# A change to a kernel

A Trainium2 kernel in Tile. Each change is traced through the code before it is run; then its result is given, and at the end why.

## The inputs

From the reference program:

~~~python
D_MODEL = 1024
BATCH = 1
SEQ = 512
DEPTH = 2
GRID_W = 64
CTX_LEN = 256
HEAD_DIM = 64
BRANCH_WIDTH = D_MODEL // 2
FOURIER_GROUP_DIM = 64
FOURIER_GROUPS = BRANCH_WIDTH // FOURIER_GROUP_DIM
CONV_WIDTH = BRANCH_WIDTH
CONV_KERNEL = 31
GQA_Q_HEADS = BRANCH_WIDTH // HEAD_DIM
GQA_GROUP = 4
GQA_KV_HEADS = GQA_Q_HEADS // GQA_GROUP
DIFF_QK_DIM = HEAD_DIM
DIFF_V_DIM = 2 * HEAD_DIM
DIFF_HEADS = BRANCH_WIDTH // DIFF_V_DIM
N_BRANCH = 4
FFN_HIDDEN = -(-8 * D_MODEL // (3 * 256)) * 256
ROPE_BASE = 10000.0
AXIS_ROT_DIM = HEAD_DIM // 2
Q_BLOCK = 128
EPS = 1e-6
LN_EPS = 1e-5
_IN_SIZES = (BRANCH_WIDTH,
             2 * CONV_WIDTH,
             GQA_Q_HEADS * HEAD_DIM,
             GQA_KV_HEADS * HEAD_DIM,
             GQA_KV_HEADS * HEAD_DIM,
             DIFF_HEADS * 2 * DIFF_QK_DIM,
             DIFF_HEADS * 2 * DIFF_QK_DIM,
             DIFF_HEADS * DIFF_V_DIM,
             N_BRANCH * D_MODEL)
IN_COLS = sum(_IN_SIZES)
~~~

The reference program's inputs, by name, type and shape:

~~~text
x: float32 [1, 512, 1024]
c: float32 [1, 1024]
ctx: float32 [1, 256, 1024]
c_ctx: float32 [1024]
w_ada: float32 [2, 1024, 6144]
b_ada: float32 [2, 6144]
norm_mix: float32 [2, 1024]
w_in: float32 [2, 1024, 7936]
w_four: float32 [2, 512, 1024]
conv_w: float32 [2, 31, 512]
conv_b: float32 [2, 512]
conv_ln_g: float32 [2, 512]
conv_ln_b: float32 [2, 512]
w_conv: float32 [2, 512, 1024]
q_norm: float32 [2, 64]
k_norm: float32 [2, 64]
w_gqa: float32 [2, 512, 1024]
lam_q1: float32 [2, 64]
lam_k1: float32 [2, 64]
lam_q2: float32 [2, 64]
lam_k2: float32 [2, 64]
diff_norm: float32 [2, 128]
w_diff: float32 [2, 512, 1024]
w_out: float32 [2, 1024, 1024]
norm_ffn: float32 [2, 1024]
w_ffn1: float32 [2, 1024, 2816]
w_ffn3: float32 [2, 1024, 2816]
w_ffn2: float32 [2, 2816, 1024]
final_norm: float32 [1024]
~~~

## The kernel

This version passes the check below. Parts that the changes do not touch are left out, as marked.

~~~python
import math
from contextlib import ExitStack
import numpy as np
import concourse.bass as bass
import concourse.tile as tile
from concourse import mybir
from concourse.masks import make_identity
from concourse._compat import with_exitstack
F32 = mybir.dt.float32
F32R = mybir.dt.float32r
AF = mybir.ActivationFunctionType
ALU = mybir.AluOpType
AX = mybir.AxisListType
PSUM = bass.MemoryType.PSUM
DRAM = bass.MemoryType.DRAM
P = 128
D = 1024
NC_ = D // P
X = 512
CT = 256
NTOK = X + CT
DEPTH = 2
FF = 2816
NF = FF // P
KT = 31
EPS = 1e-6
LN_EPS = 1e-5
UB = X + KT - 1 + CT + KT - 1
AB = UB - (KT - 1)
CO = X + KT - 1
OFF_F, OFF_C, OFF_GQ, OFF_GK, OFF_GV, OFF_DQ, OFF_DK, OFF_DV, OFF_G = (
    0, 512, 1536, 2048, 2176, 2304, 2816, 3328, 3840)
def segs(lo, hi):
    out = []
    if lo < X:
        out.append((lo, min(hi, X), 0))
    if hi > X:
        out.append((max(lo, X), hi, 1))
    return out
@with_exitstack
def block_kernel(ctx: ExitStack, tc: tile.TileContext, x, c, ctx_in, c_ctx, w_ada, b_ada, norm_mix, w_in,
# ... lines 42 to 45 left out
    cp = ctx.enter_context(tc.tile_pool(name="cp", bufs=1))
    hp = ctx.enter_context(tc.tile_pool(name="hp", bufs=1))
    accp = ctx.enter_context(tc.tile_pool(name="accp", bufs=8))
    wp = ctx.enter_context(tc.tile_pool(name="wp", bufs=4))
    tp = ctx.enter_context(tc.tile_pool(name="tp", bufs=3))
    smp = ctx.enter_context(tc.tile_pool(name="smp", bufs=6))
    dp = ctx.enter_context(tc.tile_pool(name="dp", bufs=1, space=DRAM))
    def ttile(n=512, name="t"):
        t = tp.tile([P, 512], F32, tag="t", name=name)
        return t[:, :n]
    ident = cp.tile([P, P], F32, name="ident")
    make_identity(nc, ident)
    ones2 = cp.tile([P, 2], F32, name="ones2")
    nc.vector.memset(ones2, 1.0)
    half2 = cp.tile([P, 2], F32, name="half2")
# ... lines 61 to 63 left out
    mean1 = cp.tile([P, 1], F32, name="mean1")
    nc.vector.memset(mean1, 1.0 / 512)
    mhalf = cp.tile([P, 16], F32, name="mhalf")
    nc.vector.memset(mhalf, -0.5)
    cosT = cp.tile([P, X], F32, name="cosT")
    sinT = cp.tile([P, X], F32, name="sinT")
    cols = cp.tile([P, 4, P], F32, name="cols")
    sil = cp.tile([P, NC_, 32], F32, name="sil")
    neglam = cp.tile([P, DEPTH], F32, name="neglam")
    xd = dp.tile([NC_, P, NTOK], F32, name="xd")
    C_BADA, C_NM, C_NF = 0, 96, 112
    mods = {}
    def col(g, i):
        return cols[:, g, i:i + 1]
    psx = ctx.enter_context(ExitStack())
    def ada_steps(l, b, ptile, wtile):
        pa = ptile()
        for k in range(NC_):
            for j in range(4):
                w = wtile()
                c0 = b * 2048 + j * 512
                nc.sync.dma_start(w, w_ada[l, k * P:(k + 1) * P, c0:c0 + 512])
                nc.tensor.matmul(pa[32 * j:32 * j + 32, :512], lhsT=sil[:, k, :], rhs=w,
                                 start=(k == 0), stop=(k == NC_ - 1), tile_position=(0, 32 * j))
            yield
        row = ttile(name="adarow")
        nc.vector.tensor_copy(row, pa[:, :512])
        pt = ptile()
        for q in range(4):
            nc.tensor.transpose(pt[:, q * P:(q + 1) * P], row[:, q * P:(q + 1) * P], ident)
        if b == 0:
            mods[l] = cp.tile([P, 48, 2], F32, tag=f"mod{l}", name=f"mod{l}")
        m = mods[l]
        src = pt[:, :512].rearrange("p (q j r) -> p j q r", q=4, j=4, r=32)[:, :, :, 0:2]
        nc.vector.tensor_copy(m[:, b * 16:(b + 1) * 16, :].rearrange("p (j q) r -> p j q r", j=4), src)
        for r in range(2):
            nc.vector.tensor_add(m[:, b * 16:(b + 1) * 16, r], m[:, b * 16:(b + 1) * 16, r],
                                 cols[:, 0, C_BADA + 48 * l + 16 * b:C_BADA + 48 * l + 16 * (b + 1)])
        def fold(o, cn):
            for r in range(2):
                nc.vector.tensor_scalar(m[:, o:o + 8, r], m[:, o:o + 8, r], 1.0, None, op0=ALU.add)
                nc.vector.tensor_mul(m[:, o:o + 8, r], m[:, o:o + 8, r], cols[:, 0, cn + 8 * l:cn + 8 * l + 8])
        if b == 0:
            fold(8, C_NM)
        if b == 1:
            nc.vector.tensor_scalar(m[:, 16:24, :], m[:, 16:24, :], 0.5, None, op0=ALU.mult)
        if b == 2:
            fold(32, C_NF)
        yield
    xT = []
    with ExitStack() as st:
        ip = st.enter_context(tc.tile_pool(name="ip", bufs=1, reuse_waits="tile"))
        ps = st.enter_context(tc.tile_pool(name="ips", bufs=8, space=PSUM, reuse_waits="tile"))
        rows = [ip.tile([P, P], F32, name=f"rows{g}") for g in range(4)]
# ... lines 118 to 134 left out
        xrow = ip.tile([P, 6, D], F32, name="xrow")
        nc.scalar.dma_start(xrow[:, 0:4], x.rearrange("o (t p) d -> p (o t) d", p=P))
        nc.scalar.dma_start(xrow[:, 4:6], ctx_in.rearrange("o (t p) d -> p (o t) d", p=P))
        for g in (3, 0, 1, 2):
            pc = ps.tile([P, 512], F32, tag="T", name="pc")
# ... lines 140 to 142 left out
        th = smp.tile([P, 16], F32, tag="sil", name="th")
# ... lines 144 to 152 left out
        for cch in range(NC_):
            xc = accp.tile([P, NTOK], F32, tag="acc", name="xT")
            for lo, hi in ((0, 384), (384, 768)):
                pt = ps.tile([P, 512], F32, tag="T", name="ptx")
# ... lines 157 to 160 left out
        for _ in ada_steps(0, 0, lambda: ps.tile([P, 512], F32, tag="T", name="pa"), lambda: ip.tile([P, 512], F32, tag="wada", name="wada", bufs=16)):
# ... lines 162 to 164 left out
        lamv = ip.tile([P, 4, DEPTH, 64], F32, name="lamv")
        for i, v in enumerate((lam_q1, lam_k1, lam_q2, lam_k2)):
            nc.scalar.dma_start(lamv[:, i], v.unsqueeze(0).to_broadcast([P, DEPTH, 64]))
        lq = ip.tile([P, 2, DEPTH, 64], F32, name="lq")
        ls = ip.tile([P, 2, DEPTH], F32, name="ls")
# ... lines 170 to 177 left out
    def rstd(stat, n, scale, eps, name="r"):
        v = smp.tile([P, 16], F32, tag="var", name="var")
        nc.vector.tensor_scalar(v[:, :n], stat, scale, eps, op0=ALU.mult, op1=ALU.add)
        r = smp.tile([P, 16], F32, tag="rst", name=name)
        nc.gpsimd.tensor_tensor(r[:, :n], v[:, :n], mhalf[:, :n], op=ALU.pow)
        return r
    def norm_range(bank, xs, h, mod, oA, oB, lo, hi):
        nt = (hi - lo) // P
        acc = ttile(hi - lo, "nacc")
# ... lines 187 to 193 left out
        pst = bank()
# ... lines 195 to 200 left out
        for k in range(NC_):
            hn = ttile(hi - lo, "hn")
            nc.vector.tensor_mul(hn, xs[k][:, lo:hi], pb[:, :hi - lo])
            for a, b, rr in segs(lo, hi):
                nc.vector.tensor_scalar(hn[:, a - lo:b - lo], hn[:, a - lo:b - lo], mod[:, oA + k, rr:rr + 1],
                                        mod[:, oB + k, rr:rr + 1], op0=ALU.mult, op1=ALU.add)
            nc.scalar.copy(h[:, 0, k, lo:hi], hn)
            nc.vector.tensor_sub(h[:, 1, k, lo:hi], hn, h[:, 0, k, lo:hi])
    def wsplit(st, n):
        wh = wp.tile([P, 4, P], F32R, tag="wh", name="wh")
        nc.scalar.copy(wh[:, :n], st[:, :n])
        wl = wp.tile([P, 4, P], F32R, tag="wl", name="wl")
        nc.vector.tensor_sub(wl[:, :n], st[:, :n], wh[:, :n])
        return [(wh[:, i], wl[:, i]) for i in range(n)]
    def wload(W, r0, c0, nk):
        res = []
        for kb in range(0, nk, 4):
            n = min(4, nk - kb)
            s = wp.tile([P, 4, P], F32, tag="ws", name="ws", bufs=3)
            nc.sync.dma_start(s[:, :n], W[r0 + kb * P:r0 + (kb + n) * P, c0:c0 + P].rearrange("(c p) n -> p c n", p=P))
            res += wsplit(s, n)
        return res
    def wload_pair(W, j):
        res = []
        for kb in range(0, NC_, 4):
            s = wp.tile([P, 4, P], F32, tag="ws", name="ws", bufs=3)
            for a in range(2):
                c0 = OFF_GQ + 64 * (j + 4 * a)
                nc.sync.dma_start(s[:, :, 64 * a:64 * a + 64],
                                  W[kb * P:(kb + 4) * P, c0:c0 + 64].rearrange("(c p) n -> p c n", p=P))
            res += wsplit(s, 4)
        return res
    def wload_gqa(W, c0):
        s = wp.tile([P, 4, P], F32, tag="ws", name="ws", bufs=3)
        for a in range(2):
            nc.sync.dma_start(s[64 * a:64 * a + 64],
                              W[256 * a:256 * a + 256, c0:c0 + P].rearrange("(c p) n -> p c n", p=64))
        return wsplit(s, 4)
    def mm3(o, ws, xh, xl):
        n = len(ws)
        for k in range(n):
            wh, wl = ws[k]
            nc.tensor.matmul(o, lhsT=wh, rhs=xh(k), start=(k == 0), stop=False)
            nc.tensor.matmul(o, lhsT=wh, rhs=xl(k), start=False, stop=False)
            nc.tensor.matmul(o, lhsT=wl, rhs=xh(k), start=False, stop=(k == n - 1))
    for l in range(DEPTH):
        last = l == DEPTH - 1
        NT = X if last else NTOK
        nqt = NT // P
        halves = [(0, X)] if last else [(0, 384), (384, 768)]
        kvh = [(0, 384), (384, 768)]
        mod = mods[l]
        cw = 1 + l
        with ExitStack() as st:
            sp = st.enter_context(tc.tile_pool(name="sp", bufs=10, reuse_waits="tile"))
            pp = st.enter_context(tc.tile_pool(name="pp", bufs=1, space=PSUM, reuse_waits="tile"))
            def stile(shape, dt=F32, name="s"):
                n = 1
                for d in shape:
                    n *= d
                t = sp.tile([P, 2 * NTOK], dt, tag="s", name=name)
                v = t[:, :n]
                if len(shape) == 2:
                    v = v.rearrange("p (a b) -> p a b", a=shape[0])
                if len(shape) == 3:
                    v = v.rearrange("p (a b c) -> p a b c", a=shape[0], b=shape[1])
                return v
            def etile(n=NTOK, name="e"):
                t = sp.tile([P, NTOK], F32, tag="e", name=name, bufs=3)
                return t[:, :n]
            def fbank():
                return pp.tile([P, 512], F32, tag="f", name="pf", bufs=2)
            def bank():
                return pp.tile([P, 512], F32, tag="T", name="pT", bufs=2)
            def sbank():
                return pp.tile([P, 2, NTOK], F32, tag="S", name="pS", bufs=1)
            h = hp.tile([P, 2, NC_, NTOK], F32R, tag="h", name="h")
            for lo, hi in ((0, X), (X, NTOK)):
                norm_range(bank, xT, h, mod, 8, 0, lo, hi)
            for k in range(NC_):
                nc.gpsimd.dma_start(xd[k, :, :NT], xT[k][:, :NT])
            def hh(lo, hi):
                return (lambda k: h[:, 0, k, lo:hi]), (lambda k: h[:, 1, k, lo:hi])
            def gt_tile(n):
                t = sp.tile([P, halves[0][1]], F32, tag="g", name="tg", bufs=2)
                return t[:, :n]
            def unit(ws, lo, hi):
                o = fbank()
                mm3(o[:, :hi - lo], ws, *hh(lo, hi))
                return o[:, :hi - lo]
            r52 = [(0, X)] if last else [(0, X), (X, NTOK)]
            NU = X + KT - 1 if last else UB
            NA = X if last else AB
            def utile(n, name):
                return sp.tile([P, NU], F32, tag="u", name=name, bufs=5)[:, :n]
# ... lines 296 to 313 left out
            def conv_taps():
                for cch in range(4):
                    a = utile(NA, "ca")
                    for t in range(KT):
                        u = ub[cch][:, t:t + NA]
                        w = cols[:, cw, 4 * t + cch:4 * t + cch + 1]
                        if t == 0:
                            nc.vector.tensor_scalar(a, u, w, col(3, 4 * l + cch), op0=ALU.mult, op1=ALU.add)
                        else:
                            nc.vector.scalar_tensor_tensor(a, u, w, a, op0=ALU.mult, op1=ALU.add)
                    ca.append(a)
            NR = 384 if not last else 256
            zs = stile([4, NR], name="zs")
            zd = stile([4, NR], name="zd")
            zm = smp.tile([P, 4, 2], F32, tag="zm", name="zm", bufs=1)
# ... lines 329 to 356 left out
            us = [stile([3, X], name="us") for _ in range(2)]
            for kt, isd, so in nkt:
# ... lines 359 to 365 left out
                if mid:
                    gi = 1 if so else 0
                    pz = bank()
                    for cch in range(4):
                        nc.tensor.matmul(pz[0:1, cch * P:(cch + 1) * P], lhsT=zm[:, cch, gi:gi + 1], rhs=c64,
                                         start=True, stop=True)
                    nc.scalar.copy(us[kt // 3][0:1, kt % 3], pz[0:1])
            yhl = []
            for cch in range(4):
                y = stile([2, NTOK], F32R, "yf")
                po = bank()
                for kt in range(4):
                    nc.tensor.matmul(po, lhsT=us[kt // 3][:, kt % 3, cch * P:(cch + 1) * P], rhs=dft[kt // 2][:, kt % 2],
                                     start=(kt == 0), stop=(kt == 3))
                nc.scalar.copy(y[:, 0, 0:X], po)
                nc.vector.tensor_sub(y[:, 1, 0:X], po, y[:, 0, 0:X])
                if not last:
                    po = bank()
                    for kt in range(4, 6):
                        nc.tensor.matmul(po[:, :CT], lhsT=us[kt // 3][:, kt % 3, cch * P:(cch + 1) * P],
                                         rhs=dftb[:, 1 + kt - 4], start=(kt == 4), stop=(kt == 5))
                    nc.scalar.copy(y[:, 0, X:], po[:, :CT])
                    nc.vector.tensor_sub(y[:, 1, X:], po[:, :CT], y[:, 0, X:])
                yhl.append(y)
            macc = []
            def gate_units(b, yh):
                res = []
                for n in range(NC_):
                    box = {}
                    for hi_, (lo, hi) in enumerate(halves):
                        def f(n=n, lo=lo, hi=hi, hi_=hi_, box=box):
                            if hi_ == 0:
                                box["g"] = wload(w_in[l], 0, OFF_G + b * D + n * P, NC_)
                                if b == 2:
                                    box["y"] = wload_gqa(w_gqa[l], n * P)
                                else:
                                    box["y"] = wload((w_four, w_conv, None, w_diff)[b][l], 0, n * P, 4)
                                if b == 0:
                                    macc.append(accp.tile([P, NTOK], F32, tag="acc", name="macc"))
                            pg = unit(box["g"], lo, hi)
                            tg = gt_tile(hi - lo)
                            nc.scalar.activation(tg, pg, AF.Tanh, scale=0.5)
                            py = fbank()[:, :hi - lo]
                            mm3(py, box["y"], lambda k: yh[k][:, 0, lo:hi], lambda k: yh[k][:, 1, lo:hi])
                            m = macc[n][:, lo:hi]
                            if b == 0:
                                nc.vector.scalar_tensor_tensor(m, tg, 1.0, py, op0=ALU.add, op1=ALU.mult)
                            else:
                                nc.vector.scalar_tensor_tensor(tg, tg, 1.0, py, op0=ALU.add, op1=ALU.mult)
                                nc.vector.tensor_add(m, m, tg)
                        res.append(f)
                return res
            four_units = gate_units(0, yhl)
            def rot_rope(src, o):
                rot = ttile(X, "rot")
                for bl in range(4):
                    nc.gpsimd.dma_start(rot[bl * 32:bl * 32 + 32], src[(bl ^ 1) * 32:(bl ^ 1) * 32 + 32, :X])
                nc.vector.tensor_mul(rot, rot, sinT)
                nc.vector.tensor_mul(src[:, :X], src[:, :X], cosT)
                nc.vector.tensor_add(o[:, :X], src[:, :X], rot)
            def split(src, n, name):
                y = stile([2, NTOK], F32R, name)
                nc.scalar.copy(y[:, 0, :n], src[:, :n])
                nc.vector.tensor_sub(y[:, 1, :n], src[:, :n], y[:, 0, :n])
                return y
            def split_q(e, n):
                y = stile([2, NTOK], F32R, "qhl")
                for a in range(2):
                    p0, p1 = slice(64 * a, 64 * a + 64), slice(64 - 64 * a, 128 - 64 * a)
                    nc.scalar.copy(y[p0, a, :n], e[p0, :n])
                    nc.vector.tensor_sub(y[p1, a, :n], e[p0, :n], y[p0, a, :n])
                return y
            def split_k(e):
                ys = [stile([2, NTOK], F32R, "khl") for _ in range(2)]
                for a in range(2):
                    p0, p1 = slice(64 * a, 64 * a + 64), slice(64 - 64 * a, 128 - 64 * a)
                    nc.scalar.copy(ys[0][p0, a], e[p0])
                    nc.vector.tensor_sub(ys[1][p0, a], e[p0], ys[0][p0, a])
                    for y in ys:
                        nc.gpsimd.dma_start(y[p1, a], y[p0, a])
                return ys
            def qk_gqa(ws, hs, gcol, isq):
                n = hs[-1][1]
                e = sp.tile([P, NT], F32, tag="qe", name="qe", bufs=1) if isq else etile(name="ke")
                pst = bank()
                for lo, hi in hs:
                    pu = unit(ws, lo, hi)
                    sq = ttile(hi - lo, "sq")
                    nc.scalar.activation(sq, pu, AF.Square)
                    nc.scalar.activation(e[:, lo:hi], pu, AF.Copy, scale=gcol)
                    for t in range(lo // P, hi // P):
                        nc.tensor.matmul(pst[:, 2 * t:2 * t + 2], lhsT=sq[:, t * P - lo:(t + 1) * P - lo], rhs=half2,
                                         start=True, stop=True)
                rot_rope(e, e)
                nt = n // P
                r = rstd(pst[:, :2 * nt], 2 * nt, 1.0 / 64, EPS)
                if isq:
                    rq = smp.tile([P, 12], F32, tag="rq", name="rq", bufs=2)
                    nc.vector.tensor_scalar(rq[:, :2 * nt], r[:, :2 * nt], 0.125, None, op0=ALU.mult)
                    return e, rq
                for lo, hi in hs:
                    pr = bank()
                    for t in range(lo // P, hi // P):
                        for a in range(2):
                            nc.tensor.matmul(pr[64 * a:64 * a + 64, t * P - lo:(t + 1) * P - lo],
                                             lhsT=r[:, 2 * t + a:2 * t + a + 1].to_broadcast([P, 64]), rhs=ident,
                                             start=True, stop=True)
                    nc.vector.tensor_mul(e[:, lo:hi], e[:, lo:hi], pr[:, :hi - lo])
                return split_k(e)
            def v_tok(ws, store):
                e = etile(name="vf")
                for lo, hi in kvh:
                    nc.scalar.copy(e[:, lo:hi], unit(ws, lo, hi))
                for a, b in ((0, 4), (4, 6)):
                    pv = bank()
                    for t in range(a, b):
                        nc.tensor.transpose(pv[:, (t - a) * P:(t - a + 1) * P], e[:, t * P:(t + 1) * P], ident)
                    store(pv[:, :(b - a) * P], a, b)
            def scores(q, k, t, ko, nk):
                S = sbank()
                for a in range(2):
                    cuts = [0, 512, NTOK] if a == 0 else [0, 256, NTOK]
                    for c0, c1 in zip(cuts, cuts[1:]):
                        c1 = min(c1, nk)
                        if c0 >= c1:
                            continue
                        for i in range(2):
                            nc.tensor.matmul(S[:, a, c0:c1], lhsT=q[:, a, t * P:(t + 1) * P],
                                             rhs=k[i][:, a, ko + c0:ko + c1], start=(i == 0), stop=(i == 1))
                return S
            def softmax_exp(S, nk, scale):
                nm = smp.tile([P, 2], F32, tag="nm", name="nm")
                ss = smp.tile([P, 2], F32, tag="ss", name="ss")
                nc.vector.reduce_max(nm, S[:, :, :nk], axis=AX.X, negate=True)
                if isinstance(scale, float):
                    nc.vector.tensor_scalar(nm, nm, scale, None, op0=ALU.mult)
                else:
                    nc.vector.tensor_mul(nm, nm, scale)
                es = []
                for a in range(2):
                    e = etile(nk, "e")
                    sc = scale if isinstance(scale, float) else scale[:, a:a + 1]
                    nc.scalar.activation(e, S[:, a, :nk], AF.Exp, bias=nm[:, a:a + 1], scale=sc, accum_out=ss[:, a:a + 1])
                    es.append(e)
                nc.vector.reciprocal(ss, ss)
                return es, ss
            def transp(e, nkt):
                pt = stile([2, 6, P], F32R, "pt")
                for a in range(0, nkt, 4):
                    b = min(nkt, a + 4)
                    pb = bank()
                    for t in range(a, b):
                        nc.tensor.transpose(pb[:, (t - a) * P:(t - a + 1) * P], e[:, t * P:(t + 1) * P], ident)
                    src = pb[:, :(b - a) * P].rearrange("p (t q) -> p t q", q=P)
                    nc.scalar.copy(pt[:, 0, a:b], src)
                    nc.vector.tensor_sub(pt[:, 1, a:b], src, pt[:, 0, a:b])
                return pt
            def krange(t):
                return (0, NTOK) if t < 4 else (X, CT)
            yc = []
            def conv_ln():
                chs = ca
                accs = [etile(name="cs")]
                rr = [(0, X, 0)] if last else [(0, X, 0), (X, NTOK, CO)]
                s = accs[0]
                for a, b, o in rr:
                    nc.vector.tensor_add(s[:, a:b], chs[0][:, o:o + b - a], chs[1][:, o:o + b - a])
                    for i in (2, 3):
                        nc.vector.tensor_add(s[:, a:b], s[:, a:b], chs[i][:, o:o + b - a])
                vs = etile(name="vs")
                for a, b, o in rr:
                    pm = bank()
                    nc.tensor.matmul(pm[:, :b - a], lhsT=mean1.to_broadcast([P, P]), rhs=s[:, a:b], start=True, stop=True)
                    for i in range(4):
                        nc.vector.tensor_sub(chs[i][:, o:o + b - a], chs[i][:, o:o + b - a], pm[:, :b - a])
                        if i == 0:
                            nc.scalar.activation(vs[:, a:b], chs[i][:, o:o + b - a], AF.Square)
                        else:
                            q = ttile(b - a, "csq")
                            nc.scalar.activation(q, chs[i][:, o:o + b - a], AF.Square)
                            nc.vector.tensor_add(vs[:, a:b], vs[:, a:b], q)
                    pst = bank()
                    nt = (b - a) // P
                    for t in range(nt):
                        nc.tensor.matmul(pst[:, t:t + 1], lhsT=vs[:, a + t * P:a + (t + 1) * P], rhs=ones2[:, 0:1],
                                         start=True, stop=True)
                    r = rstd(pst[:, :nt], nt, 1.0 / 512, LN_EPS)
                    pr = bank()
                    for t in range(nt):
                        nc.tensor.transpose(pr[:, t * P:(t + 1) * P], r[:, t:t + 1].to_broadcast([P, P]), ident)
                    for i in range(4):
                        v = chs[i][:, o:o + b - a]
                        nc.vector.tensor_mul(v, v, pr[:, :b - a])
                for i in range(4):
                    for a, b, o in rr:
                        v = chs[i][:, o:o + b - a]
                        nc.scalar.activation(v, v, AF.Identity, scale=col(3, 8 + 4 * l + i), bias=col(3, 16 + 4 * l + i))
                        t = ttile(b - a, "ct")
                        nc.scalar.activation(t, v, AF.Tanh)
                        nc.vector.scalar_tensor_tensor(v, t, 1.0, v, op0=ALU.add, op1=ALU.mult)
            def conv_split():
                rr = [(0, X, 0)] if last else [(0, X, 0), (X, NTOK, CO)]
                for i in range(4):
                    y = stile([2, NTOK], F32R, "yc")
                    for a, b, o in rr:
                        v = ca[i][:, o:o + b - a]
                        nc.scalar.copy(y[:, 0, a:b], v)
                        nc.vector.tensor_sub(y[:, 1, a:b], v, y[:, 0, a:b])
                    yc.append(y)
            kg = qk_gqa(wload(w_in[l], 0, OFF_GK, NC_), kvh, col(3, 44 + l), False)
            vg = stile([6, 2, P], F32R, "vg")
            def store_vg(pv, a, b):
                src = pv.rearrange("p (t g d) -> p t g d", g=2, d=64)
                nc.scalar.copy(vg[:, a:b, :, 0:64], src)
                nc.vector.tensor_sub(vg[:, a:b, :, 64:128], src, vg[:, a:b, :, 0:64])
            v_tok(wload(w_in[l], 0, OFF_GV, NC_), store_vg)
            def ytile(name):
                return sp.tile([P, NT], F32, tag="y", name=name, bufs=4 if last else 2)
            def park(ys, name):
                if last:
                    return
                for i in range(2):
                    if i < len(ys) and not isinstance(ys[i], tuple):
                        d = dp.tile([P, NTOK], F32, name=f"{name}{i}")
                        nc.gpsimd.dma_start(d, ys[i])
                        ys[i] = (d,)
            def unpark(ys, name):
                res = [None] * 4
                for i in (2, 3, 0, 1):
                    y = ys[i]
                    if isinstance(y, tuple):
                        t = ytile(name)
                        nc.gpsimd.dma_start(t, y[0])
                        y = t
                    res[i] = split(y, NT, name)
                return res
            def proj_q(j):
                return qk_gqa(wload_pair(w_in[l], j), halves, col(3, 42 + l), True)
            class Filler:
                def __init__(self, units, steps):
                    self.u, self.n, self.steps, self.i, self.d = units, len(units), steps, 0, 0
                def step(self):
                    self.i += 1
                    want = self.n * self.i // self.steps
                    while self.d < want:
                        self.u[self.d]()
                        self.d += 1
            yg = []
            qn = proj_q(0)
            fill = Filler(four_units, 4 * nqt)
            for j in range(4):
                qe, rq = qn
                q = split_q(qe, NT)
                y = ytile("yg")
                yg.append(y)
                for t in range(nqt):
                    ko, nk = krange(t)
                    S = scores(q, kg, t, ko, nk)
                    es, ss = softmax_exp(S, nk, rq[:, 2 * t:2 * t + 2])
                    if t % 2 == 0:
                        pvs = pp.tile([P, 512], F32, tag="pv", name="pv", bufs=1)
                    k0, nkt_ = ko // P, nk // P
                    for a in range(2):
                        nc.vector.tensor_scalar(es[a], es[a], ss[:, a:a + 1], None, op0=ALU.mult)
                        pt = transp(es[a], nkt_)
                        c0 = a * 256 + (t % 2) * P
                        for w in range(2):
                            for kt in range(nkt_):
                                nc.tensor.matmul(pvs[:, c0:c0 + P], lhsT=vg[:, k0 + kt, a], rhs=pt[:, w, kt],
                                                 start=(kt == 0 and w == 0), stop=(kt == nkt_ - 1 and w == 1))
                    if t % 2 == 1:
                        lo = (t - 1) * P
                        tb = ttile(512, "pvb")
                        nc.scalar.copy(tb[0:64], pvs[64:128])
                        for a in range(2):
                            nc.vector.tensor_add(y[64 * a:64 * a + 64, lo:lo + 256], tb[0:64, 256 * a:256 * a + 256],
                                                 pvs[0:64, 256 * a:256 * a + 256])
                    fill.step()
                    if t == 1 and j < 3:
                        qn = proj_q(j + 1)
                park(yg, "ygd")
            conv_taps()
            conv_ln()
            ygh = unpark(yg, "ygh")
            yd = []
            fill = Filler(gate_units(2, ygh), 4 * nqt)
            def qk_diff(c0, hs):
                n = hs[-1][1]
                ws = wload(w_in[l], 0, c0, NC_)
                e = etile(name="qkd")
                for lo, hi in hs:
                    nc.scalar.copy(e[:, lo:hi], unit(ws, lo, hi))
                rot_rope(e, e)
                return split_k(e) if hs is kvh else split_q(e, n)
            for hd in range(4):
                k = qk_diff(OFF_DK + hd * P, kvh)
                q = qk_diff(OFF_DQ + hd * P, halves)
                v = stile([2, 6, P], F32R, "vd")
                def store_vd(pv, a, b, v=v):
                    src = pv.rearrange("p (t d) -> p t d", d=P)
                    nc.scalar.copy(v[:, 0, a:b], src)
                    nc.vector.tensor_sub(v[:, 1, a:b], src, v[:, 0, a:b])
                v_tok(wload(w_in[l], 0, OFF_DV + hd * P, NC_), store_vd)
                o = ytile("yd")
                yd.append(o)
                for t in range(nqt):
                    ko, nk = krange(t)
                    S = scores(q, k, t, ko, nk)
                    es, ss = softmax_exp(S, nk, 0.125)
                    nc.vector.tensor_mul(ss[:, 1:2], ss[:, 1:2], neglam[:, l:l + 1])
                    nc.scalar.activation(es[1], es[1], AF.Copy, scale=ss[:, 1:2])
                    nc.vector.scalar_tensor_tensor(es[0], es[0], ss[:, 0:1], es[1], op0=ALU.mult, op1=ALU.add)
                    pt = transp(es[0], nk // P)
                    if t % 4 == 0:
                        pvs = pp.tile([P, 512], F32, tag="pv", name="pv", bufs=1)
                    k0 = ko // P
                    nkt_ = nk // P
                    for i, (vi, pi) in enumerate(((0, 0), (1, 0), (0, 1))):
                        for kt in range(nkt_):
                            nc.tensor.matmul(pvs[:, (t % 4) * P:(t % 4 + 1) * P], lhsT=v[:, vi, k0 + kt],
                                             rhs=pt[:, pi, kt], start=(kt == 0 and i == 0),
                                             stop=(kt == nkt_ - 1 and i == 2))
                    if t % 4 == 3 or t == nqt - 1:
                        lo = (t // 4) * 512
                        n = (t + 1) * P - lo
                        nc.scalar.copy(o[:, lo:lo + n], pvs[:, :n])
                    fill.step()
                for lo, hi in halves:
                    sq = ttile(hi - lo, "osq")
                    nc.scalar.activation(sq, o[:, lo:hi], AF.Square)
                    nt = (hi - lo) // P
                    pst = bank()
                    for t in range(nt):
                        nc.tensor.matmul(pst[:, t:t + 1], lhsT=sq[:, t * P:(t + 1) * P], rhs=ones2[:, 0:1],
                                         start=True, stop=True)
                    r = rstd(pst[:, :nt], nt, 1.0 / P, EPS)
                    pr = bank()
                    for t in range(nt):
                        nc.tensor.transpose(pr[:, t * P:(t + 1) * P], r[:, t:t + 1].to_broadcast([P, P]), ident)
                    nc.vector.scalar_tensor_tensor(o[:, lo:hi], o[:, lo:hi], col(3, 40 + l),
                                                   pr[:, :hi - lo], op0=ALU.mult, op1=ALU.mult)
                park(yd, "ydd")
            conv_split()
            ada = []
            if l == 0:
                ada = [ada_steps(0, b, lambda: sbank().rearrange("p a b -> p (a b)"), lambda: etile(512, "wada")) for b in (1, 2)]
            def dense(units):
                for f in units:
                    f()
                    for _ in range(2):
                        if ada:
                            try:
                                next(ada[0])
                            except StopIteration:
                                ada.pop(0)
            ydh = unpark(yd, "ydh")
            dense(gate_units(1, yc))
            dense(gate_units(3, ydh))
        with ExitStack() as st:
            gp = st.enter_context(tc.tile_pool(name="gp", bufs=14, reuse_waits="tile"))
            pf = st.enter_context(tc.tile_pool(name="pf", bufs=1, space=PSUM, reuse_waits="tile"))
            def fbank():
                return pf.tile([P, 512], F32, tag="f", name="pf", bufs=5)
            def tbank():
                return pf.tile([P, 512], F32, tag="T", name="pT", bufs=2)
            mg = []
            xT = []
            oh = [(0, 256), (256, 512)] if last else [(0, X), (X, NTOK)]
            for n in range(NC_):
                mg.append(gp.tile([P, 2, NTOK], F32R, tag="g", name="mg"))
            for lo, hi in oh:
                for n in range(NC_):
                    nc.scalar.copy(mg[n][:, 0, lo:hi], macc[n][:, lo:hi])
                    nc.vector.tensor_sub(mg[n][:, 1, lo:hi], macc[n][:, lo:hi], mg[n][:, 0, lo:hi])
            for n in range(NC_):
                xc = accp.tile([P, NTOK], F32, tag="acc", name="xT")
                nc.gpsimd.dma_start(xc[:, :NT], xd[n, :, :NT])
                xT.append(xc)
            def resid(pu, n, lo, hi, og):
                for a, b, rr in segs(lo, hi):
                    nc.vector.scalar_tensor_tensor(xT[n][:, a:b], pu[:, a - lo:b - lo], mod[:, og + n, rr:rr + 1],
                                                   xT[n][:, a:b], op0=ALU.mult, op1=ALU.add)
            h = hp.tile([P, 2, NC_, NTOK], F32R, tag="h", name="h")
            for lo, hi in oh:
                for n in range(NC_):
                    ws = wload(w_out[l], 0, n * P, NC_)
                    pu = fbank()[:, :hi - lo]
                    mm3(pu, ws, lambda k: mg[k][:, 0, lo:hi], lambda k: mg[k][:, 1, lo:hi])
                    resid(pu, n, lo, hi, 16)
                norm_range(tbank, xT, h, mod, 32, 24, lo, hi)
            ada = []
            if not last:
                ada = [ada_steps(l + 1, b, lambda: pf.tile([P, 512], F32, tag="ada", name="pa"),
                                 lambda: gp.tile([P, 512], F32, tag="wada", name="wada", bufs=4)) for b in range(3)]
            def ffn_up(f, g, rngs):
                w1 = wload(w_ffn1[l], 0, f * P, NC_)
                w3 = wload(w_ffn3[l], 0, f * P, NC_)
                for lo, hi in rngs:
                    p1 = fbank()[:, :hi - lo]
                    mm3(p1, w1, lambda k: h[:, 0, k, lo:hi], lambda k: h[:, 1, k, lo:hi])
                    t = gp.tile([P, 512], F32, tag="tf", name="tf", bufs=2)[:, :hi - lo]
# ... lines 767 to 773 left out
            for gi, grp_ in enumerate(groups):
                gt = []
                for f in grp_:
                    gt.append(gp.tile([P, 2, NTOK], F32R, tag="g", name="g"))
# ... lines 778 to 799 left out
            if last:
                gb = gp.tile([P, 2 * NTOK], F32, tag="g", name="gb")[:, :D]
                nc.gpsimd.dma_start(gb, final_norm.unsqueeze(0).to_broadcast([P, D]))
                for lo, hi in oh:
# ... lines 804 to 817 left out
                    for t in range(nt):
                        ot = gp.tile([P, 2 * NTOK], F32, tag="g", name="ot")
# ... lines 820 to 827 left out
def _consts():
# ... lines 829 to 835 left out
    t_cos = np.tile(cs, (4, 1)).astype(np.float32)
    t_sin = np.concatenate([-sn, sn, -sn, sn], 0).astype(np.float32)
    def dft(L):
        n2 = L // 2
        k = np.arange(n2)[:, None]
        j = np.arange(L)[None, :]
        s = 1.0 / math.sqrt(L * 64)
        a = 2 * np.pi * ((k * j) % L) / L
        lo = -np.sin(a)
        lo[0] = 1.0 - 2.0 * (np.arange(L) % 2)
        return (np.concatenate([np.cos(a), lo], 0) * s).astype(np.float32)
# ... lines 847 to 851 left out
_INS = ['x', 'c', 'ctx', 'c_ctx', 'w_ada', 'b_ada', 'norm_mix', 'w_in', 'w_four', 'conv_w', 'conv_b', 'conv_ln_g',
        'conv_ln_b', 'w_conv', 'q_norm', 'k_norm', 'w_gqa', 'lam_q1', 'lam_k1', 'lam_q2', 'lam_k2', 'diff_norm',
        'w_diff', 'w_out', 'norm_ffn', 'w_ffn1', 'w_ffn3', 'w_ffn2', 'final_norm']
_CONSTS = ['t_cos', 't_sin', 't_dft', 't_dftc', 't_c64', 't_s64']
_OUTS = [((1, X, D), 'float32')]
def kernel(**inputs):
# ... lines 858 to 862 left out
    for name in _INS + _CONSTS:
        a = np.ascontiguousarray(consts[name] if name in consts else inputs[name])
        arrays[f"in_{name}_dram"] = a
        args.append(nc.dram_tensor(f"in_{name}_dram", a.shape, mybir.dt.from_np(a.dtype), kind="ExternalInput").ap())
    for i, (shape, dtype) in enumerate(_OUTS):
        args.append(nc.dram_tensor(f"out_{i}_dram", shape, mybir.dt.from_np(np.dtype(dtype)), kind="ExternalOutput").ap())
# ... lines 869 to 873 left out
~~~

## The check

Each version is built for the chip and then run in the instruction-level simulator with its race detector on. The run must end, and the outputs must be finite and agree with the reference within bounds. A version can fail by a data race, a semaphore race, a deadlock, NaN or inf, wrong values, a read of memory that it has not written, or a refusal by the build. The simulator fills memory that was never written with NaN and refuses most reads of bytes that still belong to an earlier tile. Tile gives a tile its slot at its first write; tiles of one tag take their slots in the order in which the code first writes them, while other ready work may be reordered; a deadlock over slots is found when the kernel is built.

## Change 1, to the kernel above

~~~diff
--- before.py
+++ after.py
@@ -243,6 +243,19 @@
             nc.tensor.matmul(o, lhsT=wh, rhs=xh(k), start=(k == 0), stop=False)
             nc.tensor.matmul(o, lhsT=wh, rhs=xl(k), start=False, stop=False)
             nc.tensor.matmul(o, lhsT=wl, rhs=xh(k), start=False, stop=(k == n - 1))
+    def mm3g(o, ws, xh, xl):
+        n = len(ws)
+        cols_ = o.shape[-1]
+        for k in range(n):
+            wh, wl = ws[k]
+            nc.tensor.matmul(o, lhsT=wh, rhs=xh(k), start=(k == 0), stop=False)
+            nc.tensor.matmul(o, lhsT=wh, rhs=xl(k), start=False, stop=False)
+            nc.tensor.matmul(o, lhsT=wl, rhs=xh(k), start=False, stop=(k == n - 1))
+            if k % 2 == 1:
+                yield 6 * cols_ / 2400.0
+    def drain(g):
+        for _ in g:
+            pass
     for l in range(DEPTH):
         last = l == DEPTH - 1
         NT = X if last else NTOK
@@ -402,11 +415,12 @@
                                     box["y"] = wload((w_four, w_conv, None, w_diff)[b][l], 0, n * P, 4)
                                 if b == 0:
                                     macc.append(accp.tile([P, NTOK], F32, tag="acc", name="macc"))
-                            pg = unit(box["g"], lo, hi)
+                            pg = fbank()[:, :hi - lo]
+                            yield from mm3g(pg, box["g"], *hh(lo, hi))
                             tg = gt_tile(hi - lo)
                             nc.scalar.activation(tg, pg, AF.Tanh, scale=0.5)
                             py = fbank()[:, :hi - lo]
-                            mm3(py, box["y"], lambda k: yh[k][:, 0, lo:hi], lambda k: yh[k][:, 1, lo:hi])
+                            yield from mm3g(py, box["y"], lambda k: yh[k][:, 0, lo:hi], lambda k: yh[k][:, 1, lo:hi])
                             m = macc[n][:, lo:hi]
                             if b == 0:
                                 nc.vector.scalar_tensor_tensor(m, tg, 1.0, py, op0=ALU.add, op1=ALU.mult)
@@ -444,25 +458,31 @@
                     for y in ys:
                         nc.gpsimd.dma_start(y[p1, a], y[p0, a])
                 return ys
-            def qk_gqa(ws, hs, gcol, isq):
+            def qk_gqa(ws, hs, gcol, isq, res):
                 n = hs[-1][1]
                 e = sp.tile([P, NT], F32, tag="qe", name="qe", bufs=1) if isq else etile(name="ke")
-                pst = bank()
+                sqs = []
                 for lo, hi in hs:
-                    pu = unit(ws, lo, hi)
+                    pu = fbank()[:, :hi - lo]
+                    yield from mm3g(pu, ws, *hh(lo, hi))
                     sq = ttile(hi - lo, "sq")
                     nc.scalar.activation(sq, pu, AF.Square)
                     nc.scalar.activation(e[:, lo:hi], pu, AF.Copy, scale=gcol)
+                    sqs.append((sq, lo, hi))
+                rot_rope(e, e)
+                yield None
+                pst = bank()
+                for sq, lo, hi in sqs:
                     for t in range(lo // P, hi // P):
                         nc.tensor.matmul(pst[:, 2 * t:2 * t + 2], lhsT=sq[:, t * P - lo:(t + 1) * P - lo], rhs=half2,
                                          start=True, stop=True)
-                rot_rope(e, e)
                 nt = n // P
                 r = rstd(pst[:, :2 * nt], 2 * nt, 1.0 / 64, EPS)
                 if isq:
                     rq = smp.tile([P, 12], F32, tag="rq", name="rq", bufs=2)
                     nc.vector.tensor_scalar(rq[:, :2 * nt], r[:, :2 * nt], 0.125, None, op0=ALU.mult)
-                    return e, rq
+                    res += [e, rq]
+                    return
                 for lo, hi in hs:
                     pr = bank()
                     for t in range(lo // P, hi // P):
@@ -471,7 +491,7 @@
                                              lhsT=r[:, 2 * t + a:2 * t + a + 1].to_broadcast([P, 64]), rhs=ident,
                                              start=True, stop=True)
                     nc.vector.tensor_mul(e[:, lo:hi], e[:, lo:hi], pr[:, :hi - lo])
-                return split_k(e)
+                res += split_k(e)
             def v_tok(ws, store):
                 e = etile(name="vf")
                 for lo, hi in kvh:
@@ -572,7 +592,8 @@
                         nc.scalar.copy(y[:, 0, a:b], v)
                         nc.vector.tensor_sub(y[:, 1, a:b], v, y[:, 0, a:b])
                     yc.append(y)
-            kg = qk_gqa(wload(w_in[l], 0, OFF_GK, NC_), kvh, col(3, 44 + l), False)
+            kg = []
+            drain(qk_gqa(wload(w_in[l], 0, OFF_GK, NC_), kvh, col(3, 44 + l), False, kg))
             vg = stile([6, 2, P], F32R, "vg")
             def store_vg(pv, a, b):
                 src = pv.rearrange("p (t g d) -> p t g d", g=2, d=64)
@@ -599,40 +620,89 @@
                         y = t
                     res[i] = split(y, NT, name)
                 return res
-            def proj_q(j):
-                return qk_gqa(wload_pair(w_in[l], j), halves, col(3, 42 + l), True)
+            def proj_q(j, res):
+                yield from qk_gqa(wload_pair(w_in[l], j), halves, col(3, 42 + l), True, res)
             class Filler:
-                def __init__(self, units, steps):
-                    self.u, self.n, self.steps, self.i, self.d = units, len(units), steps, 0, 0
-                def step(self):
-                    self.i += 1
-                    want = self.n * self.i // self.steps
-                    while self.d < want:
-                        self.u[self.d]()
-                        self.d += 1
+                def __init__(self, gens, quanta):
+                    self.g = list(gens)
+                    self.left = quanta
+                    self.cost = 0.0
+                    self.b = 0.0
+                    self.pend = []
+                def run(self, w):
+                    if self.left > 0:
+                        self.b += self.cost * w / self.left
+                    while self.g and self.b > 0:
+                        try:
+                            c_ = next(self.g[0])
+                        except StopIteration:
+                            self.g.pop(0)
+                            if self.pend:
+                                self.g.insert(0, self.pend.pop(0))
+                            continue
+                        if c_ is None:
+                            return
+                        self.b -= c_
+                def flush(self):
+                    while self.g:
+                        drain(self.g.pop(0))
+            def ranges_cost(nmm):
+                return sum(nmm * (hi - lo) / 2400.0 for lo, hi in halves)
+            steps = [(j, t) for j in range(4) for t in range(nqt)]
+            def wt(t):
+                return 1.0 if t < 4 else 0.45
             yg = []
-            qn = proj_q(0)
-            fill = Filler(four_units, 4 * nqt)
-            for j in range(4):
-                qe, rq = qn
-                q = split_q(qe, NT)
-                y = ytile("yg")
-                yg.append(y)
-                for t in range(nqt):
+            qs = [[]]
+            drain(proj_q(0, qs[0]))
+            q0 = split_q(qs[0][0], NT)
+            with tc.manual_schedule(engines={mybir.EngineType.PE}):
+                def pairup(us):
+                    k = len(halves)
+                    def both(i):
+                        for f in us[i:i + k]:
+                            yield from f()
+                    return [both(i) for i in range(0, len(us), k)]
+                qs.append([])
+                fill = Filler([proj_q(1, qs[1])] + pairup(four_units), sum(3 * wt(t) for _, t in steps))
+                fill.cost = 8 * ranges_cost(36) + 3 * ranges_cost(24)
+                qcur = {0: (q0, qs[0][1])}
+                def issue(i):
+                    j, t = steps[i]
                     ko, nk = krange(t)
+                    q, rq = qcur[j]
                     S = scores(q, kg, t, ko, nk)
-                    es, ss = softmax_exp(S, nk, rq[:, 2 * t:2 * t + 2])
+                    return softmax_exp(S, nk, rq[:, 2 * t:2 * t + 2])
+                nxt = issue(0)
+                for i, (j, t) in enumerate(steps):
+                    if t == 0:
+                        y = ytile("yg")
+                        yg.append(y)
+                    ko, nk = krange(t)
+                    k0, nkt_ = ko // P, nk // P
+                    es, ss = nxt
+                    for a in range(2):
+                        nc.vector.tensor_scalar(es[a], es[a], ss[:, a:a + 1], None, op0=ALU.mult)
+                    if i + 1 < len(steps):
+                        nxt = issue(i + 1)
                     if t % 2 == 0:
                         pvs = pp.tile([P, 512], F32, tag="pv", name="pv", bufs=1)
-                    k0, nkt_ = ko // P, nk // P
+                    pts = []
                     for a in range(2):
-                        nc.vector.tensor_scalar(es[a], es[a], ss[:, a:a + 1], None, op0=ALU.mult)
-                        pt = transp(es[a], nkt_)
+                        pts.append(transp(es[a], nkt_))
+                        fill.run(wt(t))
+                    if t == nqt - 2 and j < 3:
+                        assert len(qs[j + 1]) == 2, (j, t)
+                    for a in range(2):
                         c0 = a * 256 + (t % 2) * P
                         for w in range(2):
                             for kt in range(nkt_):
-                                nc.tensor.matmul(pvs[:, c0:c0 + P], lhsT=vg[:, k0 + kt, a], rhs=pt[:, w, kt],
+                                nc.tensor.matmul(pvs[:, c0:c0 + P], lhsT=vg[:, k0 + kt, a], rhs=pts[a][:, w, kt],
                                                  start=(kt == 0 and w == 0), stop=(kt == nkt_ - 1 and w == 1))
+                        if a == 0 and t == nqt - 2 and j < 3:
+                            qcur[j + 1] = (split_q(qs[j + 1][0], NT), qs[j + 1][1])
+                            if j < 2:
+                                qs.append([])
+                                fill.pend.append(proj_q(j + 2, qs[j + 2]))
                     if t % 2 == 1:
                         lo = (t - 1) * P
                         tb = ttile(512, "pvb")
@@ -640,15 +710,24 @@
                         for a in range(2):
                             nc.vector.tensor_add(y[64 * a:64 * a + 64, lo:lo + 256], tb[0:64, 256 * a:256 * a + 256],
                                                  pvs[0:64, 256 * a:256 * a + 256])
-                    fill.step()
-                    if t == 1 and j < 3:
-                        qn = proj_q(j + 1)
-                park(yg, "ygd")
+                    fill.run(wt(t))
+                    if t == nqt - 1:
+                        park(yg, "ygd")
+                fill.flush()
             conv_taps()
             conv_ln()
             ygh = unpark(yg, "ygh")
             yd = []
-            fill = Filler(gate_units(2, ygh), 4 * nqt)
+            class Filler2:
+                def __init__(self, units, steps):
+                    self.u, self.n, self.steps, self.i, self.d = units, len(units), steps, 0, 0
+                def step(self):
+                    self.i += 1
+                    want = self.n * self.i // self.steps
+                    while self.d < want:
+                        drain(self.u[self.d]())
+                        self.d += 1
+            fill = Filler2(gate_units(2, ygh), 4 * nqt)
             def qk_diff(c0, hs):
                 n = hs[-1][1]
                 ws = wload(w_in[l], 0, c0, NC_)
@@ -711,7 +790,7 @@
                 ada = [ada_steps(0, b, lambda: sbank().rearrange("p a b -> p (a b)"), lambda: etile(512, "wada")) for b in (1, 2)]
             def dense(units):
                 for f in units:
-                    f()
+                    drain(f())
                     for _ in range(2):
                         if ada:
                             try:
~~~

### Trace

1. The hunks in order.
- `mm3g` and `drain`: a generator form of `mm3` that yields after odd `k`, and its exhauster.
- `gate_units.f`: becomes a generator. It touches tags `f` (2 banks), `g` (2), `wh`/`wl` (4 each), `ws` (3) and `acc`.
- `qk_gqa`: a generator that keeps the `sq` tiles (tag `t`, 3 slots) across `rot_rope` and `yield None`. `pst` (tag `T`, 2) is taken later, and results go into `res`.
- K projection: drained into the list `kg`.
- New `Filler` with `run`, `pend` and `flush`, plus `proj_q(j, res)`.
- Attention loop: runs under `manual_schedule` for PE. Scores of step i+1 are issued before the transposes of step i. Two `pt` tiles (tag `s`, 10) are live, and tags `e` (3), `S` (1), `pv` (1), `qe` (1), `rq` (2) and `y` are touched.
- `Filler2` and `dense`: drain the generators.

2. Does `mm3g` compute what `mm3` does? It issues the same three matmuls per `k`, with `start=(k == 0)` on the first and `stop` on the last. For n=8 it yields at k=1,3,5,7; for n=4 at 1,3. No yield is missed at the end, since n is even. `cols_` is 384 in layer 0 and 512 in layer 1, so a yield is worth 0.96 or 1.28.

3. An accumulation group in an `f` bank now stays open while other matmuls run. The Trainium skill's PSUM page says a `first_mm` clears bits over its own 2 KiB bank and the quadrants written. Interleaved writes go to `S`, `T` and `pv`, which are other tiles in other banks. No second `f` group opens inside an unfinished one, because `run` advances only `self.g[0]`. The group's bits survive.

4. Every caller must exhaust the generators. K uses `drain(qk_gqa(...))`; `proj_q(0)` is drained; `dense` calls `drain(f())`; `Filler2.step` drains. `v_tok` and `qk_diff` still call the unchanged `unit`. `res += split_k(e)` mutates the caller's list, giving `kg` two entries, as `k[i]` in `scores` needs. `drain` passes through the `None` yield.

5. Does the assertion `len(qs[j + 1]) == 2` hold? Layer 0: weights per j are 4 + 2·0.45 = 4.9, so quanta = 3·4·4.9 = 58.8. Cost = 8·11.52 + 3·7.68 = 115.2, or 1.959 per unit weight. A projection costs 2·4·0.96 = 7.68. Before the assertion at j=0, t=4 there are 12 full runs and two of 0.45: about 25. `proj_q(1)` reaches its `None` within four or so runs and resumes at the next, since `b` stays positive. It holds.

6. Middle trip: `proj_q(2)` enters `pend` at j=0, t=4. At worst a pair just begun costs 11.52, then 7.68, total 19.2. Until the assertion at j=1, t=4 the weights are 0.45 + 1.35 + 12 + 0.9 = 14.7, giving 28.8. It holds, and j=2 is alike. Layer 1: quanta 48, cost 76.8, 1.6 per run. A pair is 7.68 and a projection 5.12, together 12.8. There are 1+3+3+3+2 = 12 runs, giving 19.2. At j=0 eight runs give 12.8 against 5.12. This holds too.

7. `flush` empties `g` but not `pend`. Could a projection be lost? The last append is at j=1 (`if j < 2`), and the assertion at j=2 proves it ran. The eight gate pairs are in `g`, so all `macc` writes are made by `flush`.

8. Does `issue(i + 1)` ever find `qcur` unset? At t=nqt-1 it asks for (j+1, 0). `qcur[j + 1]` was set at t=nqt-2, between the a=0 and a=1 products. The source `qe` is then complete.

9. Tag `e`, 3 slots, is the tight one. At the second exponential of step i+1, es0(i), es1(i) and es0(i+1) are held, making a fourth tile. It must wait for the transposes of es0(i), coded later. Is there a ring? On PE the order is scores(i+1), then transposes(i). Scores(i+1) need `S`, freed by exponentials of i; transposes(i) need the scaled es0(i), whose `tensor_scalar` precedes `issue`, and up to two `T` banks, freed by copies of earlier work. They do not need anything from exponential a=1 of i+1.

10. Suppose even ACT keeps code order, with that exponential ahead of the `pt` copies. With nk=768 the es0 transposes use two banks (4 tiles, then 2), and `T` has two, so both groups finish without a new copy. es0(i) is released and the exponential runs. DVE's `reciprocal(ss)` waits on it, but the scaling it needs is earlier. Next, es0(i+2) takes es1(i)'s slot, released by transposes already ahead on PE, and scores(i+2) wait only on the exponentials of i+1. The pattern repeats to step 23 (15 in layer 1), where no issue follows.

11. Tag `s`: `yhl` 4, `kg` 2, `vg` 1, q 1 makes 8, and two `pts` make exactly 10. The new q at t=nqt-2 could be the eleventh. However, old q's last scores, those of t=nqt-1, were issued earlier in that iteration, and `pts[0]` was read by the a=0 products. Room exists, and at t=nqt-1 the count is again 10.

12. Tag `t`: sq0, sq1 and `rot` occupy three, then `tb` may come during the pause. `rot`'s last read, the add in `rot_rope`, is before `yield None`, so a slot frees. Were `tb` tied to sq0's slot instead, the pause would be in run two of an odd t. The `half2` matmuls then follow the current products on PE and do not wait on `tb`. A pause in run three resumes in the next step's first run, before new `pvs` is written. No ring either way.

13. `qe` has one slot. `proj_q(j+2)` is appended after `split_q` read the old one, and its tile is written only once started. `rq` has two: the one being overwritten belongs to j-1 relative to the current head, whose softmaxes are all issued. `nm`/`ss` have six slots against two live steps.

14. Weight slots: a pair holds 3 `wh` and 3 `wl` of 4, and the next load waits only for matmuls already earlier on PE. `pg` and `py` alternate in two `f` banks, read by `tanh` and the multiply-add coded directly after.

15. `pvs` has one slot: the next write at even t waits for the `tb` copy and adds of t-1, coded before. Its a=0 group closes before a=1 starts in the same bank, so cleared bits harm no open sum. `y` is first written at t=1, and in layer 0 those of j=0 and j=1 are parked at t=nqt-1, after the last add.

16. Closures: `f` binds `lo, hi, box` as defaults; `hh(lo, hi)` captures its own pair; `pairup` runs halves in order, so `box` is filled before the second half. No new operand kind appears. The Trainium skill does not say how `manual_schedule` is checked; its use here rests on unseen builder code.

17. Weighing: no failing access was found. The riskiest is the second exponential of step i+1 into es0(i)'s slot, closed by `pts.append(transp(es[a], nkt_))`, whose PE work depends on nothing behind that exponential. Residual risk is a slot deadlock at build. The forecast is a pass.

Verdict before the run: it passes the check (chance of passing: 82 in 100).

### Result

The version passed the check.

## Why change 1 passed

A near version deadlocked:

~~~text
DeadlockException: Deadlock detected!
Tile wh_1973 (needed by I-1974, InstTensorCopy from kernel.py::211) is waiting for a slot of tag 'wh' (without tag= or offset=, a tile's tag is its name) of pool 'wp' (bufs=4); all of that tag's slots are held by wh_1828, wh_1834, wh_1840, wh_1966.
Tile ws_2242 (needed by I-2243, InstDMACopy from kernel.py::220) is waiting for a slot of tag 'ws' (without tag= or offset=, a tile's tag is its name) of pool 'wp' (bufs=3); all of that tag's slots are held by ws_1970, ws_2230, ws_2236.
If the tiles on a line above must be live at the same time, raise bufs= for their tag or give some of them another tag.
[cut]
~~~

From that version to this one (the hunks that bear on the fault; one other is left out):

~~~diff
--- before.py
+++ after.py
@@ -629,7 +629,5 @@
                     self.cost = 0.0
                     self.b = 0.0
-                def add(self, gen, cost):
-                    self.g.insert(0, gen)
-                    self.cost += cost
+                    self.pend = []
                 def run(self, w):
                     if self.left > 0:
@@ -640,4 +638,6 @@
                         except StopIteration:
                             self.g.pop(0)
+                            if self.pend:
+                                self.g.insert(0, self.pend.pop(0))
                             continue
                         if c_ is None:
@@ -657,5 +657,12 @@
             q0 = split_q(qs[0][0], NT)
             with tc.manual_schedule(engines={mybir.EngineType.PE}):
-                fill = Filler([f() for f in four_units], sum(3 * wt(t) for _, t in steps))
+                def pairup(us):
+                    k = len(halves)
+                    def both(i):
+                        for f in us[i:i + k]:
+                            yield from f()
+                    return [both(i) for i in range(0, len(us), k)]
+                qs.append([])
+                fill = Filler([proj_q(1, qs[1])] + pairup(four_units), sum(3 * wt(t) for _, t in steps))
                 fill.cost = 8 * ranges_cost(36) + 3 * ranges_cost(24)
                 qcur = {0: (q0, qs[0][1])}
@@ -678,7 +685,4 @@
                     if i + 1 < len(steps):
                         nxt = issue(i + 1)
-                    if t == 1 and j < 3:
-                        qs.append([])
-                        fill.g.insert(0, proj_q(j + 1, qs[j + 1]))
                     if t % 2 == 0:
                         pvs = pp.tile([P, 512], F32, tag="pv", name="pv", bufs=1)
@@ -698,4 +701,7 @@
                         if a == 0 and t == nqt - 2 and j < 3:
                             qcur[j + 1] = (split_q(qs[j + 1][0], NT), qs[j + 1][1])
+                            if j < 2:
+                                qs.append([])
+                                fill.pend.append(proj_q(j + 2, qs[j + 2]))
                     if t % 2 == 1:
                         lo = (t - 1) * P
~~~

The weak place is the four-slot `wh` tag. A gate pair holds three `wh` tiles from its first half until the k=3 matmuls of the `pg` group of its last half: two in `box["g"]`, one in `box["y"]`; the second of `box["g"]` stays until that group ends, and the last stays until the final `py` matmul. A Q projection needs two more, since `wload_pair` calls `wsplit` twice and each `mm3g` group uses both. Three plus two is five.

This version keeps them apart. `pairup` makes both halves one generator, and `if self.pend:` with `self.g.insert(0, self.pend.pop(0))` stands under `except StopIteration`, so a projection starts only when no pair is suspended. The first projection heads the list.

The near version ran `fill.g.insert(0, proj_q(j + 1, qs[j + 1]))` at `t == 1`, in front of whatever was suspended, with the two halves as separate generators. Its message fits: `wh_1973` waits while `wh_1828`, `wh_1834`, `wh_1840` and `wh_1966` hold the tag. Likely the first three are the gate's and `wh_1966` and `wh_1973` the projection's. The gate's remaining matmuls, which would release its tiles, are coded behind the projection that waits for them. The `ws` line is likely a consequence: `ws_1970` is probably the source of the blocked copy.

The deciding rule, that a full tag makes a tile wait for a release and a cycle stops the build, comes from the message.

On a chip. No chip run of this version is shown, and a pass in the simulator leaves that open.

The trace in hindsight. The forecast was right. Step 14 decided it: "a pair holds 3 wh and 3 wl of 4" is correct, and the next load waits only on earlier matmuls. It never says why a projection cannot enter a suspended pair. Step 3 has `self.g[0]` and step 16 `pairup`, but the insertion under `StopIteration` is quoted nowhere, and step 17 ranks tag `e` first.

Step 2 is false in "512 in layer 1": the K projection runs over `kvh`, 384 columns in both layers. It is drained, so its yields cost nothing.

The budgets of steps 5 and 6 recount correctly. Step 11 needs earlier `s` tiles released, partly in left-out lines; step 16 leaves `manual_schedule` to unseen code. The pass settles both for the build, and the doubt over a slot deadlock.

To carry over. When a change suspends matmul groups in generators and places other work between them, count the weight tiles the suspended generator still holds plus those the inserted one needs, against the tag's `bufs`, at every point where insertion is allowed.
